# A change to a kernel

A Trainium2 kernel in raw Bass. Each change is traced through the code before it is run; then its result is given, and at the end why.

## The inputs

From the reference program:

~~~python
D_MODEL = 1024
BATCH = 1
SEQ = 256
DEPTH = 4
N_MIXERS = 3
PLE_DIM = 256
D_FF = 2816
EPS = 1e-6
HG_HEADS = 8
HG_DK = D_MODEL // HG_HEADS
HG_DV = D_MODEL // HG_HEADS
HG_CHUNK = 64
ML_HEADS = 4
ML_DQK = D_MODEL // 2 // ML_HEADS
ML_DV = D_MODEL // ML_HEADS
ML_CHUNK = 64
ML_GATE_CAP = 15.0
SW_HEADS = 16
SW_KV_HEADS = 4
SW_GROUP = SW_HEADS // SW_KV_HEADS
SW_HD = 64
WINDOW = 128
SW_BLOCK = 128
N_A = (DEPTH + 2) // 3
N_B = (DEPTH + 1) // 3
N_C = DEPTH // 3
DEPTH_2 = 1
HEAD_DIM = 64
BRANCH_WIDTH = D_MODEL // 2
A_GROUPS = ((128, 1), (512, 4), (2048, 16))
A_HEADS = BRANCH_WIDTH // HEAD_DIM
B_HEADS = BRANCH_WIDTH // HEAD_DIM
B_KV_HEADS = B_HEADS // 4
M_HEADS = 4
M_HEAD_DIM = BRANCH_WIDTH // M_HEADS
N_MEM = 256
GRID_W = 64
ROPE_THETA = 10000.0
Q_BLOCK = 128
NORM_EPS = 1e-6
NEG_INF = -1e30
N_BRANCHES = 3
A_QKV = 3 * len(A_GROUPS) * A_HEADS * HEAD_DIM
B_Q = B_HEADS * HEAD_DIM
B_KV = B_KV_HEADS * HEAD_DIM
M_Q = M_HEADS * M_HEAD_DIM
def setup_inputs(seed=0):
    out = dict(first_inputs(seed))
    for name, value in second_inputs(seed + 1).items():
        if name != "x":
            out[name + "_2"] = value
    return out
def setup_inputs(seed=0):
    import zlib
    import numpy as np
    out = dict(_drawn_inputs(seed))
    spreads = {}
    factors = {'hg_g_norm': 3.362,
     'ml_norm': 6.156,
     'sw_q_norm': 8.0,
     'sw_k_norm': 8.0,
     'sw_sinks': 117.573,
     'b_merge_2': 3.172,
     'q_norm_2': 3.883,
     'k_norm_2': 14.668,
     'g_mem_2': 9.524,
     'w_br_a_2': 3.67,
     'g_post_2': 5.481}
    for name, (base, spread) in spreads.items():
        noise = np.random.default_rng([zlib.crc32(name.encode()), seed]).standard_normal(out[name].shape)
        drawn = base * np.exp(spread * noise) if base else spread * noise
        out[name] = __import__('jax').numpy.asarray(drawn.astype(out[name].dtype))
    for name, factor in factors.items():
        out[name] = (out[name] * factor).astype(out[name].dtype)
    return out
~~~

## The kernel

This version passes the check below. Parts that the changes do not touch are left out, as marked.

~~~python
from contextlib import ExitStack
import numpy as np
import concourse.bass as bass
from concourse import mybir
F32 = mybir.dt.float32
F32R = mybir.dt.float32r
U8 = mybir.dt.uint8
ALU = mybir.AluOpType
ACT = mybir.ActivationFunctionType
AX_X = mybir.AxisListType.X
P = 128
T = 256
TB = T // P
D_MODEL = 1024
KC = D_MODEL // P
# ... lines 16 to 35 left out
UNIT = 2048
RAW = 4
SPLIT = 3
ROUND = 4
BANKS = 4
# ... lines 41 to 52 left out
    for kind, _ in phases:
# ... lines 54 to 126 left out
    for half in range(2):
# ... lines 128 to 181 left out
def constants():
    p = np.arange(P)
    ident = np.eye(P, dtype=np.float32)
    ones = np.ones((P, P), np.float32)
    halves = (p[:, None] // HD == p[None, :] // HD).astype(np.float32)
    causal = (p[:, None] <= p[None, :]).astype(np.float32)
    rot = np.zeros((P, P), np.float32)
# ... lines 189 to 244 left out
def build(nc, phases, x_t, p_t, mem_t, weights, smalls_d, c_common, c_levels, c_swa, c_second, out):
    begin = starts(phases)
    NU = begin[-1]["units"]
    with ExitStack() as ctx:
# ... lines 249 to 264 left out
        S = sb("scratch", [P, 18176])
        ps = ctx.enter_context(nc.psum_tensor("ps", [P, 8, 512], F32))
        eps = sb("eps", [P, 1])
        EPSB = eps[:, 0:1]
        ident, ones, halves, causal, rot, rot32 = (common[:, i * P:(i + 1) * P] for i in range(6))
# ... lines 270 to 273 left out
        def chunks(at, n, t=T):
# ... lines 275 to 283 left out
        x_updated = sem("x_updated")
        xg_ready = sem("xg_ready")
        squares_ready = sem("squares_ready")
        square_sum = sem("square_sum")
        sums_ready = sem("sums_ready")
        rstd_ready = sem("rstd_ready")
# ... lines 290 to 295 left out
        p_loaded = sem("p_loaded")
# ... lines 297 to 303 left out
        act_chain = sem("act_chain")
# ... lines 305 to 309 left out
        def at(i, what):
            return begin[i].get(what, 0)
# ... lines 312 to 316 left out
        def bank(e, ring=BANKS):
            return ps[:, e % ring, :]
        def norm_bank(i):
            return bank(at(i, "banks") + 3) if phases[i][0] == "ple" else ps[:, 7, :]
# ... lines 321 to 328 left out
        SQ = chunks(0, KC)
        SQ_SUM = S[:, UNIT:UNIT + T]
# ... lines 331 to 359 left out
        SW_BIAS = S[:, 7 * UNIT:7 * UNIT + 256]
        SE_QM, SE_KM = chunks(0, 4), chunks(1024, 4)
        SE_VM = S[:, 2048:3072].rearrange("p (b f) -> p b f", b=TB)
        SE_QB, SE_KB = chunks(3072, 4), chunks(4096, 2)
        SE_VB = S[:, 4608:4864].rearrange("p (b f) -> p b f", b=TB)
# ... lines 365 to 371 stand in the diff
        SE_Z = chunks(13568, 2)
        SE_P, SE_PT = S[:, 14080:15104], S[:, 15104:16128]
        SE_GATE = SE_X
        SE_MERGED, SE_Y, SE_YSQ = chunks(0, KC), chunks(2048, KC), chunks(5 * UNIT, KC)
        SE_YR = S[:, 4 * UNIT:4 * UNIT + T]
        SE_CONST = S[:, 16128:18176]
# ... lines 378 to 413 left out
        def dilated_groups(half):
            out = []
            QA, KA, VA = SE_A[half]
            for hp in range(2):
                for n in range(TB):
                    g = dict(slots=2, width=512, k0=0, scale=HD ** -0.5, scores=[], values=[], masked=True, hp=hp, n=n)
                    own_block = slice(n * P, (n + 1) * P)
                    for a, col, keys in ((0, 0, slice(0, T)), (1, 256, own_block), (2, 384, own_block)):
                        for h in range(2):
                            r, c = head_half(h), 2 * a + hp
                            g["scores"].append((512 * h + col, keys.stop - keys.start, QA[r, c, own_block], KA[r, c, keys]))
                    for h in range(2):
                        d = (2 * hp + h) * HD
                        vs = [(VA[:, b, a * 256 + d:a * 256 + d + HD], 4 * h + block_)
                              for a, b, block_ in ((0, 0, 0), (0, 1, 1), (1, n, 2), (2, n, 3))]
                        g["values"].append((head_half(h), 0, vs))
                    out.append(g)
            return out
# ... lines 432 to 437 left out
        def new_sems(tag, names):
            return {n: sem(f"{tag}_{n}") for n in names.split()}
        ATT = "scores bias exp probs turned pt out taken"
        own = []
        for i, (kind, _) in enumerate(phases):
# ... lines 443 to 449 stand in the diff
        def att_before(i, stage=0):
            g = 2 * SW_KV * sum(k == "sw" for k, _ in phases[:i])
            return g + sum((2, 4, 4, 4)[:stage])
# ... lines 453 to 457 left out
        def _(sp):
# ... lines 459 to 476 left out
        def _(pool):
# ... lines 478 to 480 left out
            pool.wait_ge(x_updated, KC)
            pool.dma_start(LEVELS_IN, c_levels).then_inc(consts_loaded, 16)
            pool.dma_start(SE_CONST, c_second).then_inc(second_consts, 16)
            for i, (kind, layer) in enumerate(phases):
                if kind == "ple":
                    pool.wait_ge(x_updated, KC * i)
                    pool.dma_start(PLE_P, p_t[layer]).then_inc(p_loaded, 16)
# ... lines 488 to 495 left out
        def _(pe):
# ... lines 497 to 501 left out
            def project(n, e, a, operand_ready=None, by=1, dn=0, de=0, ring=BANKS, besides={}):
                pe.wait_ge(weights_split, n + 1 + dn)
                pe.wait_ge(bank_read, e + 1 + BANKS - ring + de)
                for k in range(KC):
                    if k in besides:
                        besides[k]()
                    if operand_ready:
                        pe.wait_ge(operand_ready[0], operand_ready[1] + k // by + 1)
                    for half in range(2):
                        wc = slice(k * 256 + half * P, k * 256 + (half + 1) * P)
                        for j, (l, r) in enumerate(passes(n % SPLIT, a, k, wc, slice(0, T), True)):
                            last = nc.tensor.matmul(bank(e, ring)[:, half * T:(half + 1) * T], l, r,
                                                    start=(k == 0 and j == 0 and half == 0),
                                                    stop=(k == KC - 1 and j == 2), skip_group_check=True)
                last.then_inc(weights_used, 1)
# ... lines 517 to 542 left out
            def norm_sums(i):
                if i == 0:
                    pe.wait_ge(consts_loaded, 16)
# ... lines 546 to 551 stand in the diff
                    return
                nc.tensor.matmul(norm_bank(i)[:, 0:T], ones, SQ_SUM, start=True, stop=True).then_inc(sums_ready, 1)
            def token_columns(i):
                pe.wait_ge(rstd_ready, i + 1)
                for b in range(TB):
                    last = nc.tensor.matmul(norm_bank(i)[:, 256 + b:257 + b], rstd[0:1, b * P:(b + 1) * P],
                                            ones[0:1, 0:1], start=True, stop=True)
                last.then_inc(rcol_sums, 1)
            def ffn(i):
                n0, e0, h0 = at(i, "units"), at(i, "banks"), at(i, "hidden")
                x0 = KC * i
# ... lines 563 to 567 left out
                pe.wait_ge(rstd_ready, i + 1)
# ... lines 569 to 579 left out
                project(n0 + 3 * s - 1, e0 + 2 * s, XG)
                project(n0 + 3 * s, e0 + 2 * s + 1, XG)
                down(s - 1, n0 + 3 * s + 1)
                down(s, n0 + 3 * s + 2)
            def ple(i):
# ... lines 585 to 594 stand in the diff
                project(n0, e0, XG, (xg_ready, KC * i))
                project(n0 + 1, e0 + 1, XG)
                norm_sums(i)
                project(n0 + 2, e0 + 2, XG)
                token_columns(i)
                project(n0 + 3, e0 + 3, XG)
# ... lines 601 to 740 left out
            def group_steps(g0, groups):
                def scores(g):
                    if g >= len(groups):
                        return
                    pe.wait_ge(att["exp"], g0 + g)
                    if "ready" in groups[g]:
                        pe.wait_ge(*groups[g]["ready"])
                    for col, n, q, k in groups[g]["scores"]:
                        last = nc.tensor.matmul(ps[:, 3 + col // 512, col % 512:col % 512 + n], q, k, start=True, stop=True)
                    last.then_inc(att["scores"], 1)
# ... lines 751 to 773 left out
            def attention(g0, groups, bufs, read="exp", late=False):
                PR, PT = bufs
                def scores(g):
                    if g >= len(groups):
                        return
                    if g >= 2:
                        pe.wait_ge(att[read], g0 + g - 1)
                    if "ready" in groups[g]:
                        pe.wait_ge(*groups[g]["ready"])
                    for at_, n, q, k in groups[g]["scores"]:
                        at_ += 1024 * (g % 2)
                        last = nc.tensor.matmul(ps[:, at_ // 512, at_ % 512:at_ % 512 + n], q, k, start=True, stop=True)
                    last.then_inc(att["scores"], 1)
# ... lines 787 to 817 left out
            def sw(i):
                m = own[i]
                n0, e0 = at(i, "units"), at(i, "banks")
                def sums(p):
                    pe.wait_ge(m["sq"], p + 1)
                    nc.tensor.matmul(ps[:, 4 + p % 4, :], halves,
                                     SW_SQ[:, 2 * (p % 4):2 * (p % 4) + 2].rearrange("p c t -> p (c t)"),
                                     start=True, stop=True).then_inc(m["sums"], 1)
# ... lines 826 to 831 left out
                pe.wait_ge(m["rs"], 4)
# ... lines 833 to 838 left out
                attention(att_before(i), groups, ATT_SW, read="bias")
                w_out(i, n0 + 7, e0 + 7)
            def banks_clear(g):
                for what in ("bias", "exp", "pt", "taken"):
                    pe.wait_ge(att[what], g)
            def second(i):
# ... lines 845 to 854 stand in the diff
                                            start=True, stop=True)
                last.then_inc(m["memcols"], 1)
                project_tokens(n0 + 2, e0 + 2, MO)
                token_columns(i)
                project_tokens(n0 + 3, e0 + 3, MO)
                project(n0 + 4, e0 + 4, XG, (xg_ready, KC * i))
                for u in range(5, 8):
                    project(n0 + u, e0 + u, XG)
                for p in range(3):
                    pe.wait_ge(m["sq"], p + 1)
                    nc.tensor.matmul(ps[:, 5 + p, :], halves,
                                     SE_SQ[:, 2 * p:2 * p + 2].rearrange("p c t -> p (c t)"),
                                     start=True, stop=True).then_inc(m["sums"], 1)
                project(n0 + 8, e0 + 8, XG)
                project_tokens(n0 + 9, e0 + 9, XG)
                for p in range(3):
                    pe.wait_ge(m["x"], p + 1)
                    pair = (SE_QB[:, 2 * p:2 * p + 2] if p < 2 else SE_KB).rearrange("p c t -> p (c t)")
                    nc.tensor.matmul(ps[:, 5 + p, :], rot32, pair, start=True, stop=True).then_inc(m["rot"], 1)
# ... lines 874 to 877 left out
                for half in range(2):
                    u0 = 10 + 9 * half
                    groups = dilated_groups(0) if half else first
                    scores, turn, values = group_steps(att_before(i, 2 * half), groups)
                    def rotate(p):
                        r = 3 + 6 * half + p
                        pe.wait_ge(bank_read, e0 + u0 + p + 5)
                        if r > 3:
# ... lines 886 to 908 stand in the diff
                    turn(u)
                    scores(u + 1)
                banks_clear(att_before(i, 4))
                pe.wait_ge(bank_read, e0 + 34 + 4)
                n, e = n0 + 34, e0 + 34
                for br in range(3):
                    pe.wait_ge(m["mlo"], br + 1)
# ... lines 916 to 920 left out
                def square_sums(u):
                    if u == 0:
                        pe.wait_ge(m["merged"], 9)
                    pe.wait_ge(m["fsq"], u + 1)
# ... lines 925 to 931 left out
                square_sums(3).then_inc(m["fin"], 1)
            for i, (kind, _) in enumerate(phases):
                XG, MO = operands(i)
                {"ffn": ffn, "ple": ple, "hg": hg, "ml": ml, "sw": sw, "second": second}[kind](i)
        @block.scalar
        def _(act):
            def high(m, dm=0, turn=0):
                if m >= NU:
                    return
                act.wait_ge(raw_full[m % RAW], 16 * turn + 16 * (m // RAW + 1))
                if m >= SPLIT:
# ... lines 943 to 949 stand in the diff
                    besides()
                act.wait_ge(sums_ready, i + 1)
                sums = norm_bank(i)[:, 0:T]
                nc.scalar.activation(rstd[:], sums, ACT.Ln, bias=EPSB, scale=1.0 / D_MODEL).then_inc(act_chain, 1)
                chain[0] += 1
                act.wait_ge(act_chain, chain[0])
                nc.scalar.activation(rstd[:], rstd[:], ACT.Exp, scale=-0.5).then_inc(rstd_ready, 1)
            chain = [0]
            def link(ins):
                chain[0] += 1
                ins.then_inc(act_chain, 1)
                act.wait_ge(act_chain, chain[0])
            def ffn(i):
                n0, h0 = at(i, "units"), at(i, "hidden")
                norm(i, n0 + SPLIT)
                def up(j, n, dn=0, dh=0, turn=0, early=False):
                    act.wait_ge(up_scaled, h0 + j + 1 + dh)
                    nc.scalar.activation(FFN_T[:, 2 + j % 2], FFN_T[:, j % 2], ACT.Silu).then_inc(silu_ready, 1)
                    if not early:
                        high(n + SPLIT, dn, turn)
# ... lines 970 to 973 left out
                high(n0 + 4 + SPLIT)
# ... lines 975 to 980 stand in the diff
                        up(2 * s, n0 + 3 * s - 1, 3 * ROUND * it, 2 * ROUND * it, turn)
                        up(2 * s + 1, n0 + 3 * s, 3 * ROUND * it, 2 * ROUND * it, turn)
                        high(n0 + 3 * s + 1 + SPLIT, 3 * ROUND * it, turn)
# ... lines 984 to 986 left out
                high(n0 + 3 * s + 1 + SPLIT)
# ... lines 988 to 994 stand in the diff
                    act.wait_ge(bank_read, e0 + u + 5)
                    pair = PLE_T[:, 2 * u:2 * u + 2]
# ... lines 997 to 1005 stand in the diff
                        high(unit + u + SPLIT)
                    act.wait_ge(bank_read, e + u + 5)
                    pair = value[:, 2 * u:2 * u + 2]
                    nc.scalar.activation(pair, pair, func).then_inc(m["gate"], 1)
# ... lines 1010 to 1015 left out
            def hg(i):
                m = own[i]
                n0, e0 = at(i, "units"), at(i, "banks")
                if phases[i][1] > 0:
                    act.wait_ge(m["lbdiff"], 1)
                    nc.scalar.activation(tiny[:, 16:48], tiny[:, 16:48], ACT.Exp).then_inc(m["lbexp"], 1)
# ... lines 1022 to 1045 left out
                def gate(u):
# ... lines 1047 to 1119 left out
            def group_steps(g0, groups):
                def exps(g):
                    if g >= len(groups):
                        return
                    G = groups[g]
                    t = tiny[:, 32 * (g % 3):32 * (g % 3) + 32]
                    act.wait_ge(att["bias"], g0 + g + 1)
                    act.wait_ge(att["turned"], g0 + g)
                    scores = ps[:, 3:5, :].rearrange("p b t -> p (b t)")
                    for s in range(G["slots"]):
                        part = slice(s * G["width"], (s + 1) * G["width"])
                        p = SE_P[:, part]
                        last = nc.scalar.activation(p, p if "masked" in G else scores[:, part], ACT.Exp, bias=t[:, 4 + s:5 + s],
                                                    scale=G["scale"], accum_out=t[:, 8 + s:9 + s])
                    last.then_inc(att["exp"], 1)
                def copies(g):
                    if g >= len(groups):
                        return
                    act.wait_ge(att["turned"], g0 + g + 1)
                    act.wait_ge(att["out"], g0 + g)
                    nc.scalar.copy(SE_PT, ps[:, 5:7, :].rearrange("p b t -> p (b t)")).then_inc(att["pt"], 1)
                return exps, copies
            def attention(g0, groups, bufs, sinks=False, from_psum=False):
                PR, PT = bufs
                def exps(g):
                    if g == len(groups):
                        return
                    G = groups[g]
                    t = tiny[:, 32 * (g % 3):32 * (g % 3) + 32]
                    act.wait_ge(att["bias"], g0 + g + 1)
                    if from_psum and g >= len(PR):
                        act.wait_ge(att["turned"], g0 + g - len(PR) + 1)
                    if sinks:
                        nc.scalar.activation(t[:, 12:16], t[:, 12:16], ACT.Exp, scale=G["scale"])
                    for s in range(G["slots"]):
                        p = PR[g % len(PR)][:, s * G["width"] + G["k0"]:(s + 1) * G["width"]]
                        src = ps[:, 2 * (g % 2) + s // 2, (s % 2) * 256:(s % 2 + 1) * 256] if from_psum else p
                        last = nc.scalar.activation(p, src, ACT.Exp, bias=t[:, 4 + s:5 + s], scale=G["scale"],
                                                    accum_out=t[:, 8 + s:9 + s])
                    last.then_inc(att["exp"], 1)
# ... lines 1160 to 1171 left out
            def sw(i):
# ... lines 1173 to 1175 left out
                def roots(p0, p1):
                    for p in range(p0, p1):
                        act.wait_ge(m["sums"], p + 1)
# ... lines 1179 to 1182 left out
                    for p in range(p0, p1):
                        r = SW_SQ[:, 2 * (p % 4):2 * (p % 4) + 2]
                        nc.scalar.activation(r, r, ACT.Exp, scale=-0.5).then_inc(m["rs"], 1)
                for u in range(6):
# ... lines 1187 to 1189 left out
                    nc.scalar.activation(SW_SQ[:, 2 * (u % 4):2 * (u % 4) + 2], sw_pair(u),
                                         ACT.Square).then_inc(m["sq"], 1)
# ... lines 1192 to 1197 left out
                attention(att_before(i), quad_groups(SW_QK, SW_QK[:, 8:12], SW_V, SW_KV, True), ATT_SW, sinks=True)
                for u in range(4):
                    act.wait_ge(att["taken"], att_before(i) + 2 * u + 2)
                    nc.scalar.copy(mo_hi[:, 2 * u:2 * u + 2], SW_O[:, 2 * u:2 * u + 2]).then_inc(mo_high, 1)
                for u in range(4):
                    high(n0 + 7 + u + SPLIT)
# ... lines 1204 to 1214 stand in the diff
                    act.wait_ge(bank_read, e0 + 4 + p + 5)
                    pair = SE_QB[:, 2 * p:2 * p + 2] if p < 2 else SE_KB
                    nc.scalar.activation(SE_SQ[:, 2 * p:2 * p + 2], pair, ACT.Square).then_inc(m["sq"], 1)
                    high(n0 + 4 + p + SPLIT)
                high(n0 + 7 + SPLIT)
                for p in range(3):
                    act.wait_ge(m["sums"], p + 1)
                    ins = nc.scalar.activation(SE_SQ[:, 2 * p:2 * p + 2].rearrange("p c t -> p (c t)"), ps[:, 5 + p, :],
                                               ACT.Ln, bias=EPSB, scale=1.0 / HD)
                link(ins)
                for p in range(3):
                    r = SE_SQ[:, 2 * p:2 * p + 2]
                    nc.scalar.activation(r, r, ACT.Exp, scale=-0.5).then_inc(m["rs"], 1)
                high(n0 + 8 + SPLIT)
# ... lines 1229 to 1241 stand in the diff
                    s, c = 4 * (br % 2), 4 * BRANCHES[br]
                    act.wait_ge(m["gated"], 2 * br + 2)
                    nc.scalar.copy(mo_hi[:, s:s + 4], SE_O[:, c:c + 4]).then_inc(m["mhi"], 1)
                for u in range(6):
                    high(n0 + 28 + u + SPLIT)
                    act.wait_ge(bank_read, e0 + 28 + u + 5)
                    t = SE_GATE[u % 2]
                    nc.scalar.activation(t, t, ACT.Silu).then_inc(m["gate"], 1)
# ... lines 1250 to 1254 left out
                for br in range(3):
# ... lines 1256 to 1259 left out
                    for u in range(4):
# ... lines 1261 to 1265 left out
                        ins.then_inc(m["merge"], 1)
# ... lines 1267 to 1269 left out
                        if br == 2:
                            act.wait_ge(m["merged"], 8 + u + 1)
                            nc.scalar.copy(mo_hi[:, 2 * u:2 * u + 2],
                                           SE_MERGED[:, 2 * u:2 * u + 2]).then_inc(m["high"], 1)
# ... lines 1274 to 1276 left out
                for u in range(4):
                    act.wait_ge(bank_read, e + u + 5)
                    nc.scalar.activation(SE_YSQ[:, 2 * u:2 * u + 2], SE_Y[:, 2 * u:2 * u + 2],
                                         ACT.Square).then_inc(m["fsq"], 1)
# ... lines 1281 to 1291 left out
        def _(dve):
            chain = [0]
            def link(ins):
                chain[0] += 1
                ins.then_inc(dve_chain, 1)
                dve.wait_ge(dve_chain, chain[0])
            V = nc.vector
            def low(m, dm=0):
                if m >= NU:
                    return
                dve.wait_ge(weights_hi, m + 1 + dm)
                V.tensor_tensor(w_lo[:, m % SPLIT, :], raw[:, m % RAW, :], w_hi[:, m % SPLIT, :].bitcast(F32),
                                ALU.subtract).then_inc(weights_split, 1)
# ... lines 1305 to 1308 left out
            def sum_chunks(v, out):
                link(V.tensor_tensor(v[:, 0:4], v[:, 0:4], v[:, 4:8], ALU.add))
                link(V.tensor_tensor(v[:, 0:2], v[:, 0:2], v[:, 2:4], ALU.add))
                return V.tensor_tensor(out, v[:, 0], v[:, 1], ALU.add)
            def norm(i, early, besides=None):
                dve.wait_ge(squares_ready, i + 1)
                sum_chunks(SQ, SQ_SUM).then_inc(square_sum, 1)
                low(early)
                if besides:
                    besides()
                dve.wait_ge(rstd_ready, i + 1)
# ... lines 1320 to 1332 left out
            def next_operand(i, c0, n):
                if i + 1 == nphase:
                    return
                g = next_gain(i + 1)
                xg_hi, xg_lo = operands(i + 1)[0]
                for two in range(c0, c0 + n, 2):
                    for c in (two, two + 1):
                        V.tensor_scalar(xg_hi[:, c], x[:, c], gain(g, c), None, ALU.mult).then_inc(x_updated, 1)
                    for c in (two, two + 1):
                        dve.wait_ge(x_updated, KC * (i + 1) + c + 1)
                        V.scalar_tensor_tensor(xg_lo[:, c], x[:, c], gain(g, c), xg_hi[:, c].bitcast(F32), ALU.mult,
                                               ALU.subtract).then_inc(xg_ready, 1)
# ... lines 1345 to 1356 left out
            def ffn(i):
# ... lines 1358 to 1377 left out
                    dve.wait_ge(consts_loaded, 32)
                    link(V.tensor_copy(levels[:], LEVELS_IN))
# ... lines 1380 to 1385 stand in the diff
                        up(2 * s + 1, n0 + 3 * s, 3 * ROUND * it, 2 * ROUND * it)
                        low(n0 + 3 * s + 1 + SPLIT, 3 * ROUND * it)
# ... lines 1388 to 1391 left out
                for u in range(4):
                    if u < 3:
                        dve.wait_ge(acc_ready, at(i, "acc") + u + 1)
                    else:
                        dve.wait_ge(weights_used, n0 + HCH + STEPS)
                    two = x[:, 2 * u:2 * u + 2]
# ... lines 1398 to 1400 left out
            second_lows = []
            def ple(i):
                n0, e0 = at(i, "units"), at(i, "banks")
                to_second = phases[i + 1:i + 2] == [("second", 0)]
                norm(i, n0 + SPLIT, (lambda: memory_operand(i, 0, 4)) if to_second else None)
                def gated(u):
# ... lines 1407 to 1413 stand in the diff
                        next_operand(i, 2 * (u - 1), 2)
                    if 0 < u < 3 and to_second:
                        memory_operand(i, 2 + 2 * u, 2)
# ... lines 1417 to 1430 stand in the diff
                    dve.wait_ge(p_loaded, 16 * (at(i, "ple") + 2))
                    dve.wait_ge(weights_used, at(i, "units") + 1)
                for c in range(c0, c0 + n):
                    V.tensor_scalar(mo_hi[:, c], SE_MEM[:, c], gain(S_GMEM, c), None, ALU.mult).then_inc(ready["memhi"], 1)
                for c in range(c0, c0 + n):
                    dve.wait_ge(ready["memhi"], c + 1)
                    V.scalar_tensor_tensor(mo_lo[:, c], SE_MEM[:, c], gain(S_GMEM, c), mo_hi[:, c].bitcast(F32),
                                           ALU.mult, ALU.subtract).then_inc(ready["memready"], 1)
            def tail(i, m, unit, e, gate, value):
# ... lines 1440 to 1443 left out
                for u in range(4):
# ... lines 1445 to 1450 left out
                    dve.wait_ge(m["gate"], u + 1)
# ... lines 1452 to 1455 left out
            def residual(i, unit, e):
                for u in range(4):
                    dve.wait_ge(weights_used, unit + u + 1)
                    two = x[:, 2 * u:2 * u + 2]
                    V.tensor_tensor(two, two, pair(e + u), ALU.add).then_inc(bank_read, 1)
# ... lines 1461 to 1489 left out
            def hg(i):
# ... lines 1491 to 1494 left out
                for u in range(4):
                    if u == 2:
                        columns(i)
                    two = slice(2 * u, 2 * u + 2)
# ... lines 1499 to 1539 left out
                def normalise(p):
                    two = slice(2 * p, 2 * p + 2)
# ... lines 1542 to 1545 left out
                def multiply_gate(p):
                    two = slice(2 * p, 2 * p + 2)
# ... lines 1548 to 1555 left out
                def gate(u):
# ... lines 1557 to 1614 left out
            def ml(i):
# ... lines 1616 to 1669 left out
                for p in range(2):
                    two = slice(2 * p, 2 * p + 2)
# ... lines 1672 to 1681 left out
            def group_steps(g0, groups, place):
                def stats(g):
                    return tiny[:, 32 * (g % 3):32 * (g % 3) + 32]
                def logits(g):
                    if g >= len(groups):
                        return
                    G, t = groups[g], stats(g)
                    n = G["slots"]
                    src = ps[:, 3:5, :].rearrange("p b t -> p (b t)").rearrange("p (s k) -> p s k", s=n)
                    dve.wait_ge(att["scores"], g0 + g + 1)
                    if "masked" in G:
                        dve.wait_ge(att["turned"], g0 + g)
                        masked = SE_P.rearrange("p (s k) -> p s k", s=n)
                        mask = SE_MASK[:, G["n"], :].unsqueeze(1).broadcast_to([P, n, 512])
                        link(V.tensor_tensor(masked, src, mask, ALU.add))
                        src = masked
                    link(V.tensor_reduce(t[:, 0:n], src, AX_X, ALU.max))
                    V.tensor_scalar(t[:, 4:4 + n], t[:, 0:n], -G["scale"], None, ALU.mult).then_inc(att["bias"], 1)
                def probs(g):
                    if g >= len(groups):
                        return
                    G, t = groups[g], stats(g)
                    n, w = G["slots"], G["width"]
                    dve.wait_ge(att["exp"], g0 + g + 1)
                    link(V.reciprocal(t[:, 16:16 + n], t[:, 8:8 + n]))
                    for s in range(n):
                        p = SE_P[:, s * w:(s + 1) * w]
                        ins = V.tensor_scalar(p, p, t[:, 16 + s:17 + s], None, ALU.mult)
                    ins.then_inc(att["probs"], 1)
# ... lines 1711 to 1717 left out
            def attention(g0, groups, bufs, out, bias=None, sinks=False, besides={}):
                PR = bufs[0]
                def logits(g):
# ... lines 1721 to 1738 left out
                        link(V.scalar_tensor_tensor(mx, sink, 1.0 / G["scale"], mx, ALU.mult, ALU.max))
                        V.scalar_tensor_tensor(sx, sink, 1.0 / G["scale"], mx, ALU.mult, ALU.subtract)
                    V.tensor_scalar(t[:, 4:4 + n], t[:, 0:n], -G["scale"], None, ALU.mult).then_inc(att["bias"], 1)
                def probs(g):
                    G = groups[g]
                    t = tiny[:, 32 * (g % 3):32 * (g % 3) + 32]
                    n, w, k0 = G["slots"], G["width"], G["k0"]
                    dve.wait_ge(att["exp"], g0 + g + 1)
                    if sinks:
                        link(V.tensor_tensor(t[:, 8:8 + n], t[:, 8:8 + n], t[:, 12:12 + n], ALU.add))
                    link(V.reciprocal(t[:, 16:16 + n], t[:, 8:8 + n]))
                    for s in range(n):
                        p = PR[g % len(PR)][:, s * w + k0:(s + 1) * w]
                        ins = V.tensor_scalar(p, p, t[:, 16 + s:17 + s], None, ALU.mult)
                    ins.then_inc(att["probs"], 1)
# ... lines 1754 to 1773 left out
            def sw(i):
# ... lines 1775 to 1783 left out
                def roots(p):
                    dve.wait_ge(m["rs"], p + 1)
# ... lines 1786 to 1801 left out
                attention(att_before(i), quad_groups(SW_QK, SW_QK[:, 8:12], SW_V, SW_KV, True), ATT_SW,
                          lambda G: (SW_O[:, 2 * G["kv"]:2 * G["kv"] + 2, G["n"] * P:(G["n"] + 1) * P], slice(0, P), 2),
                          bias=alibi, sinks=True, besides={-1: lambda: (roots(4), roots(5))})
# ... lines 1805 to 1807 left out
                                    mo_hi[:, 2 * u:2 * u + 2].bitcast(F32), ALU.subtract).then_inc(mo_ready, 1)
                residual(i, n0 + 7, e0 + 7)
# ... lines 1810 to 1816 stand in the diff
                    V.tensor_tensor(SE_KM[:, 2 * u:2 * u + 2], pair(e0 + u), row(SE_RMEM, 2), ALU.mult).then_inc(bank_read, 1)
                    if u:
                        low(n0 + u + SPLIT)
                dve.wait_ge(m["memcols"], 1)
# ... lines 1821 to 1826 stand in the diff
                B = [SE_QB[:, 0:2], SE_QB[:, 2:4], SE_KB]
                for p in range(3):
# ... lines 1829 to 1832 left out
                for p in range(3):
                    dve.wait_ge(m["rs"], p + 1)
# ... lines 1835 to 1843 left out
                def rope(r, src, dst):
                    V.tensor_tensor(dst, src, row(COS, 2), ALU.mult)
                    dve.wait_ge(m["rot"], r + 1)
                    link(V.tensor_tensor(SE_Z, pair(2, True), row(SIN, 2), ALU.mult))
                    V.tensor_tensor(dst, dst, SE_Z, ALU.add).then_inc(m["roped"], 1)
                Z = [SE_O[:, 2 * p:2 * p + 2] for p in range(3)]
                def rope_sines():
                    for p in range(3):
                        dve.wait_ge(m["rot"], p + 1)
                        V.tensor_tensor(Z[p], pair(5 + p, True), row(SIN2, 2), ALU.mult)
                def rope_rest(p):
# ... lines 1855 to 1857 left out
                    V.tensor_tensor(B[p], B[p], Z[p], ALU.add).then_inc(m["roped"], 1)
# ... lines 1859 to 1864 left out
                for half in range(2):
                    u0 = 10 + 9 * half
                    QA, KA, VA = SE_A[half]
                    if half:
# ... lines 1869 to 1878 stand in the diff
                            scale(n, e, SE_X[u % 2], ring=2)
                        else:
# ... lines 1881 to 1885 left out
                        logits(u + 1)
                        if u == 0 and not half:
# ... lines 1888 to 1895 stand in the diff
                    c = 4 * BRANCHES[br]
# ... lines 1897 to 1904 stand in the diff
                    scale(n0 + 28 + u, e0 + 28 + u, t, ring=2)
                    take(u - 1)
                    low(n0 + 28 + u + SPLIT)
                    logits(u + 1)
                    dve.wait_ge(m["gate"], u + 1)
                    V.tensor_tensor(SE_O[:, c:c + 2], SE_O[:, c:c + 2], t, ALU.mult).then_inc(m["gated"], 1)
# ... lines 1911 to 1914 left out
                for br in range(3):
# ... lines 1916 to 1919 left out
                    for u in range(4):
                        t, two = SE_GATE[u % 2], SE_MERGED[:, 2 * u:2 * u + 2]
                        scale(n + 2 + u, e + u, t)
                        dve.wait_ge(m["merge"], 4 * br + u + 1)
                        if br == 0:
                            V.tensor_tensor(two, t, pair(4 + u, True), ALU.mult).then_inc(m["merged"], 1)
                        else:
                            link(V.tensor_tensor(t, t, pair(4 + u, True), ALU.mult))
                            V.tensor_tensor(two, two, t, ALU.add).then_inc(m["merged"], 1)
# ... lines 1929 to 1931 left out
                        if br == 2:
                            dve.wait_ge(m["high"], u + 1)
# ... lines 1934 to 1942 left out
                dve.wait_ge(m["frs"], 1)
# ... lines 1944 to 1979 left out
~~~

## The check

Each version is built for the chip and then run in the instruction-level simulator with its race detector on. The run must end, and the outputs must be finite and agree with the reference within bounds. A version can fail by a data race, a semaphore race, a deadlock, NaN or inf, wrong values, a read of memory that it has not written, or a refusal by the build. The simulator fills memory that was never written with NaN and refuses most reads of bytes that still belong to an earlier tile.

## Change 1, to the kernel above

~~~diff
--- before.py
+++ after.py
@@ -365,7 +365,7 @@
         SE_A = [(chunks(a, 6), chunks(a + 1536, 6), S[:, a + 3072:a + 4608].rearrange("p (b f) -> p b f", b=TB))
                 for a in (7936, 0)]
         SE_O = chunks(4864, 12)
-        SE_MSUM, SE_RMEM = S[:, 4864:5120], S[:, 5120:5376]
+        SE_MSUM, SE_RMEM = S[:, 13568:13824], S[:, 13824:14080]
         SE_MEM, SE_MSQ = chunks(4 * UNIT, KC), chunks(5 * UNIT, KC)
         SE_SQ = chunks(4 * UNIT, 6)
         SE_X = [chunks(12544 + i * 512, 2) for i in range(2)]
@@ -443,7 +443,7 @@
             names = {"hg": "lbdiff lbexp sig forget qsilu qk diag level masked copied o sq sums logs rs gate prod",
                      "ml": "wif gates lin soft row cols ucol bcast arg exp scores w num den guard gexp nrm h sq sums rs done gate prod",
                      "sw": "sq sums rs qk",
-                     "second": "memhi memready memsq memsum memsums memrs memcols sq sums rs x rot roped gate gated mhi mlo merge merged high low fsq fin frs"
+                     "second": "xfinal memhi memready memsq memsum memsums memrs memcols sq sums rs x rot roped gate gated mhi mlo merge merged high low fsq fin frs"
                      }.get(kind, "")
             own.append(new_sems(f"{kind}{i}", names) if names else {})
         att = new_sems("att", ATT)
@@ -546,6 +546,10 @@
                 if phases[i][0] == "ple":
                     pe.wait_ge(bank_read, at(i, "banks") + 4)
                 pe.wait_ge(square_sum, i + 1)
+                if phases[i + 1:i + 2] == [("second", 0)]:
+                    pe.wait_ge(own[i + 1]["memsum"], 1)
+                    nc.tensor.matmul(norm_bank(i)[:, T:2 * T], ones, SE_MSUM, start=True,
+                                     stop=True).then_inc(own[i + 1]["memsums"], 1)
                 if phases[i][0] == "second":
                     nc.tensor.matmul(in_order(norm_bank(i)[:, 0:T]), ones, token_order(SQ_SUM),
                                      start=True, stop=True).then_inc(sums_ready, 1)
@@ -585,10 +589,12 @@
                 n0, e0, x0 = at(i, "units"), at(i, "banks"), KC * i
                 pe.wait_ge(p_ready, at(i, "ple") + 1)
                 rows(n0, MO, 4, True, True, cleared=(x_updated, x0 + 1, 2))
-                project(n0 + 1, e0, XG, (xg_ready, x0), besides={4: lambda: norm_sums(i)})
+                project(n0 + 1, e0, XG, (xg_ready, x0), besides={6: lambda: norm_sums(i)})
                 project(n0 + 2, e0 + 1, XG)
                 project(n0 + 3, e0 + 2, XG)
                 pe.wait_ge(rstd_ready, i + 1)
+                if phases[i + 1:i + 2] == [("second", 0)]:
+                    pe.wait_ge(own[i + 1]["memrs"], 1)
                 project(n0 + 4, e0 + 3, XG)
             def mixer_head(i):
                 n0, e0 = at(i, "units"), at(i, "banks")
@@ -845,10 +851,7 @@
                 m = own[i]
                 n0, e0 = at(i, "units"), at(i, "banks")
                 project(n0, e0, MO, (m["memready"], 0))
-                pe.wait_ge(m["memsum"], 1)
-                nc.tensor.matmul(ps[:, 4, 0:T], ones, SE_MSUM, start=True, stop=True).then_inc(m["memsums"], 1)
-                project(n0 + 1, e0 + 1, MO)
-                norm_sums(i)
+                project(n0 + 1, e0 + 1, MO, besides={4: lambda: norm_sums(i)})
                 pe.wait_ge(m["memrs"], 1)
                 for b in range(TB):
                     last = nc.tensor.matmul(ps[:, 4, T + b:T + b + 1], SE_RMEM[0:1, b * P:(b + 1) * P], ones[0:1, 0:1],
@@ -886,23 +889,24 @@
                             pe.wait_ge(m["roped"], r)
                         nc.tensor.matmul(ps[:, 2, :], rot, SE_X[p % 2].rearrange("p c t -> p (c t)"),
                                          start=True, stop=True).then_inc(m["rot"], 1)
-                    if half:
-                        pe.wait_ge(m["roped"], 9)
-                    scores(0)
+                    if not half:
+                        scores(0)
+                    first_scores = group_steps(att_before(i, 2 + half), dilated_groups(half))[0]
                     for u in range(9):
                         n, e = n0 + u0 + u, e0 + u0 + u
                         if u < 6:
                             project(n, e, XG, ring=2)
                         else:
                             project_tokens(n, e, XG, ring=2)
+                        if u == 7:
+                            pe.wait_ge(m["roped"], 9 + 6 * half)
+                            first_scores(0)
                         if 0 < u < 7:
                             rotate(u - 1)
                         values(u - 1)
                         turn(u)
                         scores(u + 1)
                 scores, turn, values = group_steps(att_before(i, 3), dilated_groups(1))
-                pe.wait_ge(m["roped"], 15)
-                scores(0)
                 for u in range(6):
                     project(n0 + 28 + u, e0 + 28 + u, XG, ring=2)
                     values(u - 1)
@@ -943,7 +947,10 @@
                     act.wait_ge(weights_used, m + 1 - SPLIT + dm)
                 nc.scalar.copy(w_hi[:, m % SPLIT, :], raw[:, m % RAW, :]).then_inc(weights_hi, 1)
             def norm(i, early, besides=None):
-                act.wait_ge(x_updated, KC * (i + 1))
+                if phases[i][0] == "second":
+                    act.wait_ge(own[i]["xfinal"], 1)
+                else:
+                    act.wait_ge(x_updated, KC * (i + 1))
                 nc.scalar.activation(SQ, x[:], ACT.Square).then_inc(squares_ready, 1)
                 high(early)
                 if besides:
@@ -975,6 +982,9 @@
                 if i + 1 < nphase and phases[i + 1][0] == "ple":
                     act.wait_ge(p_loaded, 16 * (at(i, "ple") + 1))
                     nc.scalar.copy(mo_hi[:, 4:6], PLE_P).then_inc(p_hi_ready, 1)
+                if phases[i + 2:i + 3] == [("second", 0)]:
+                    act.wait_ge(p_loaded, 16 * (at(i, "ple") + 2))
+                    nc.scalar.activation(SE_MSQ, SE_MEM, ACT.Square).then_inc(own[i + 2]["memsq"], 1)
                 with act.Fori(0, (STEPS - 3) // ROUND) as it:
                     for s in range(2, 2 + ROUND):
                         turn = 3 * ROUND // RAW * it
@@ -988,7 +998,13 @@
                 high(n0 + 3 * s + 2 + SPLIT)
             def ple(i):
                 n0, e0 = at(i, "units"), at(i, "banks")
-                norm(i, n0 + SPLIT)
+                def memory_log():
+                    act.wait_ge(own[i + 1]["memsums"], 1)
+                    link(nc.scalar.activation(SE_RMEM, norm_bank(i)[:, T:2 * T], ACT.Ln, bias=EPSB, scale=1.0 / D_MODEL))
+                to_second = phases[i + 1:i + 2] == [("second", 0)]
+                norm(i, n0 + SPLIT, memory_log if to_second else None)
+                if to_second:
+                    nc.scalar.activation(SE_RMEM, SE_RMEM, ACT.Exp, scale=-0.5).then_inc(own[i + 1]["memrs"], 1)
                 for u in range(4):
                     if u < 3:
                         high(n0 + 1 + u + SPLIT)
@@ -997,9 +1013,6 @@
                     nc.scalar.activation(pair, pair, ACT.Sigmoid).then_inc(ple_gate, 1)
                     if u == 3:
                         high(n0 + 1 + u + SPLIT)
-                    if u == 1 and phases[i + 1:i + 2] == [("second", 0)]:
-                        act.wait_ge(p_loaded, 16 * (at(i, "ple") + 2))
-                        nc.scalar.activation(SE_MSQ, SE_MEM, ACT.Square).then_inc(own[i + 1]["memsq"], 1)
             def gates_out(i, m, unit, e, value, func):
                 for u in range(4):
                     if u < 3:
@@ -1204,11 +1217,7 @@
             def second(i):
                 m = own[i]
                 n0, e0 = at(i, "units"), at(i, "banks")
-                def memory_root():
-                    act.wait_ge(m["memsums"], 1)
-                    link(nc.scalar.activation(SE_RMEM, ps[:, 4, 0:T], ACT.Ln, bias=EPSB, scale=1.0 / D_MODEL))
-                    nc.scalar.activation(SE_RMEM, SE_RMEM, ACT.Exp, scale=-0.5).then_inc(m["memrs"], 1)
-                norm(i, n0 + SPLIT, memory_root)
+                norm(i, n0 + SPLIT)
                 for u in range(1, 4):
                     high(n0 + u + SPLIT)
                 for p in range(3):
@@ -1229,13 +1238,15 @@
                 high(n0 + 9 + SPLIT)
                 for half in range(2):
                     exps, copies = group_steps(att_before(i, 2 * half), dilated_groups(0) if half else memory_and_b())
-                    exps(0)
+                    if not half:
+                        exps(0)
                     for u in range(9):
                         high(n0 + 10 + 9 * half + u + SPLIT)
                         copies(u)
                         exps(u + 1)
+                        if u == 7:
+                            group_steps(att_before(i, 2 + half), dilated_groups(half))[0](0)
                 exps, copies = group_steps(att_before(i, 3), dilated_groups(1))
-                exps(0)
                 def fill(br):
                     if br == 2:
                         act.wait_ge(weights_used, n0 + 36)
@@ -1380,6 +1391,9 @@
                 if i + 1 < nphase and phases[i + 1][0] == "ple":
                     dve.wait_ge(p_hi_ready, at(i, "ple") + 1)
                     V.tensor_tensor(mo_lo[:, 4:6], PLE_P, mo_hi[:, 4:6].bitcast(F32), ALU.subtract).then_inc(p_ready, 1)
+                if phases[i + 2:i + 3] == [("second", 0)]:
+                    dve.wait_ge(own[i + 2]["memsq"], 1)
+                    sum_chunks(SE_MSQ, SE_MSUM).then_inc(own[i + 2]["memsum"], 1)
                 with dve.Fori(0, (STEPS - 3) // ROUND) as it:
                     for s in range(2, 2 + ROUND):
                         up(2 * s, n0 + 3 * s - 1, 3 * ROUND * it, 2 * ROUND * it)
@@ -1407,7 +1421,12 @@
                     dve.wait_ge(ple_gate, 4 * at(i, "ple") + u + 1)
                     two = PLE_T[:, 2 * u:2 * u + 2]
                     link(V.tensor_tensor(two, two, pair(4 + u, True), ALU.mult))
-                    link(V.tensor_tensor(x[:, 2 * u:2 * u + 2], x[:, 2 * u:2 * u + 2], two, ALU.add))
+                    added = V.tensor_tensor(x[:, 2 * u:2 * u + 2], x[:, 2 * u:2 * u + 2], two, ALU.add)
+                    if u == 3 and to_second:
+                        added.then_inc(own[i + 1]["xfinal"], 1)
+                        dve.wait_ge(own[i + 1]["xfinal"], 1)
+                    else:
+                        link(added)
                 for u in range(4):
                     scale(n0 + 1 + u, e0 + u, PLE_T[:, 2 * u:2 * u + 2])
                     if u and not to_second:
@@ -1417,14 +1436,11 @@
                     if u < 3:
                         low(n0 + 1 + u + SPLIT)
                     gated(u)
-                    if u == 2 and to_second:
-                        dve.wait_ge(own[i + 1]["memsq"], 1)
-                        sum_chunks(SE_MSQ, SE_MSUM).then_inc(own[i + 1]["memsum"], 1)
-                if not to_second:
-                    next_operand(i, 6, 2)
                 if to_second:
                     second_lows.append(operand_parts(i))
-                low(n0 + 4 + SPLIT)
+                else:
+                    next_operand(i, 6, 2)
+                    low(n0 + 4 + SPLIT)
             def memory_operand(i, c0, n):
                 ready = own[i + 1]
                 if c0 == 0:
@@ -1810,7 +1826,11 @@
             def second(i):
                 m = own[i]
                 n0, e0 = at(i, "units"), at(i, "banks")
-                norm(i, n0 + SPLIT, second_lows[0])
+                dve.wait_ge(squares_ready, i + 1)
+                sum_chunks(SQ, SQ_SUM).then_inc(square_sum, 1)
+                low(n0 + 2)
+                low(n0 + SPLIT)
+                second_lows[0]()
                 dve.wait_ge(m["memrs"], 1)
                 for u in range(2):
                     dve.wait_ge(weights_used, n0 + u + 1)
@@ -1821,6 +1841,7 @@
                 link(V.tensor_copy(rcol[:, 2:4], ps[:, 4, T:T + 2]))
                 for u in range(2, 4):
                     if u == 3:
+                        dve.wait_ge(rstd_ready, i + 1)
                         columns(i)
                     scale_tokens(n0 + u, e0 + u, SE_VM[:, :, 256 * (u - 2):256 * (u - 1)], 2)
                     low(n0 + u + SPLIT)
@@ -1869,10 +1890,11 @@
                         logits, probs, take = group_steps(att_before(i, 2), dilated_groups(0), place_a(0))
                     else:
                         logits, probs, take = group_steps(att_before(i, 0), memory_and_b(), place)
-                    logits(0)
+                    next_logits, next_probs, _ = group_steps(att_before(i, 2 + half), dilated_groups(half), None)
                     if not half:
+                        logits(0)
                         rope_sines()
-                    probs(0)
+                        probs(0)
                     for u in range(9):
                         n, e = n0 + u0 + u, e0 + u0 + u
                         if u < 6:
@@ -1888,8 +1910,12 @@
                             rope_rest(0)
                             rope_rest(1)
                             rope_rest(2)
+                        if u == 7:
+                            next_logits(0)
                         low(n + SPLIT)
                         probs(u + 1)
+                        if u == 7:
+                            next_probs(0)
                 def fill(br):
                     s = 4 * (br % 2)
                     dve.wait_ge(m["mhi"], br + 1)
@@ -1897,8 +1923,6 @@
                     V.tensor_tensor(mo_lo[:, s:s + 4], SE_O[:, c:c + 4], mo_hi[:, s:s + 4].bitcast(F32),
                                     ALU.subtract).then_inc(m["mlo"], 1)
                 logits, probs, take = group_steps(att_before(i, 3), dilated_groups(1), place_a(1))
-                logits(0)
-                probs(0)
                 for u in range(6):
                     t = SE_GATE[u % 2]
                     c = 4 * BRANCHES[u // 2] + 2 * (u % 2)
~~~

### Trace

1. The hunks in order:
- SE_MSUM/SE_RMEM move to S[13568:13824] and S[13824:14080].
- A new semaphore `xfinal` is added.
- `norm_sums` of the ple before second gains a matmul into norm_bank[:, T:2T], incrementing `memsums`.
- PE ple: besides key 4 becomes 6, and a `memrs` wait precedes unit n0+4.
- PE second: the memsum matmul goes, and norm_sums moves to k=4 of unit n0+1.
- PE halves: the next set's first scores move to u=7.
- ACT norm of second waits `xfinal`.
- The memory square moves into ffn, and the memory log and root into ple.
- ACT exps(0) of the next set moves to u=7.
- DVE: the memory sum moves to ffn, the last x add increments `xfinal`, low(n0+4+SPLIT) moves into second, a `rstd_ready` wait is placed at u==3, and next_logits/next_probs are placed at u=7.

2. Does the new scratch place collide in second? SE_Z is 13568..14080, exactly both buffers. SE_Z is first written by DVE `rope`. DVE itself reads SE_RMEM as a row. PE reads SE_RMEM[0:1] for the token columns, and DVE passes `dve.wait_ge(m["memcols"], 1)` before rope. SE_MSUM was read by PE before `memsums`, upstream of `memrs`, which DVE waits. Inside second this is ordered. FFN_T, PLE_T and the memory DMA are left out, so their overlap with 10240..12288 or 13568..14080 cannot be traced.

3. Who writes the memory operands before their first read? ACT in ffn waits p_loaded 16*(at+2), the same number that ple used, then squares SE_MEM and increments memsq. DVE waits memsq 1, sums, and increments memsum. PE waits memsum 1. The pool lines that issue the memory load are left out, so whether the load can arrive in ffn is not decided here. On the printed lines the chain is complete.

4. Is `xfinal` enough for ACT? gated(0..2) adds are linked, and gated(3) increments xfinal on completion, after which DVE waits for it. All eight x chunks are final at 1. The square writes SQ at 0..2048. Its last reader, the ple sum, finished before square_sum, then sums_ready, which ACT already waited for. SQ_SUM is rewritten after DVE waited the ple rstd_ready, so PE's read is over. That closes.

5. Is a weight unit lost? ple has five units, so second's n0 is ple's n0+5. The removed low(n0+4+3) is unit ple+7 = second+2. Now low(n0+2) does it, then low(n0+3). Unit second+1 is split by u=2 in ple (1+2+3=6). ACT high(second+3) waits weights_used n0+1, i.e. project(n0), which needs memready 8: 4+2+2 operands from ple. PE project(n0+1) at k=4 waits square_sum, which DVE gives before either low. No cycle. The moved rstd wait at u==3 precedes columns(i), while PE token_columns stands before project_tokens(n0+3), so this advances too.

6. Does the early start of the next attention set deadlock or overwrite? Stages are (2,4,4,4), so att_before gives offsets 0, 6 and 10. Half 0 has 6 groups: scores up to u=4, turn(5) at u=5, values(5) at u=6. At u=7 PE waits roped 9, with rotations r=3..8 all issued by u=6, and first_scores(0) waits exp 6. DVE next_logits(0) waits turned 6 before writing SE_P. ACT exps(0) waits bias 7, and next_probs waits exp 7. ACT first does high(u=7), which needs only unit u=7 used. Half 1 has 4 groups: offset 10, exp 10 and roped 15. The stats slot is 0: group 3 of half 1 had it too, but its probs ran at u=2. At u=0 of the next loop turn(0) and scores(1) follow as before, with scores(0) not repeated. That closes. V columns are read only by values, which come after.

7. Is the ple norm bank free for two sums? It is bank e0+3. `pe.wait_ge(bank_read, at(i, "banks") + 4)` says that unit e0-1 was read out. project(e0+3) waits rstd_ready and memrs, so both ACT reads end before it. The second start=True clears only bits of the bank, not the data at T:2T, and nothing accumulates there. Values survive.

8. What holds between the two sums? PE runs:
matmul(norm_bank(i)[:, T:2T], ...).then_inc(memsums), then directly matmul(norm_bank(i)[:, 0:T], ones, SQ_SUM).then_inc(sums_ready).
ACT runs Square, high(n0+SPLIT), then memory_log: `act.wait_ge(own[i + 1]["memsums"], 1)` and an Ln reading norm_bank(i)[:, T:2T]. Only afterwards does it wait sums_ready. So the Ln read is released by the first matmul alone, while the second matmul writes columns 0..255 of the same 2 KiB bank on all 128 partitions. The columns are disjoint but the bank is the same.

9. Does some other wait separate them? ACT's high(n0+3) waits weights_used n0+1, the rows unit, which PE finished before it reached k=6 of n0+1. Thus ACT normally stands at memsums already. PE waits nothing between the matmuls: memsum and square_sum come before both. Neither the write nor the read waits for the other. The Trainium skill's page "PSUM — Partial Sum Buffer" states that a TensorE write and a ScalarE read of one bank and quadrant at once collide even at disjoint columns, and asks for guarding by bank.

10. Did the earlier arrangement have this? The old memory sum lay in bank 4, the norm sum in bank 7, and project(n0+1) used the ring banks 0..3. The old Ln read of bank 4 therefore had no concurrent PE write there: the later write at ps[:, 4, T+b] waited memrs. The sharing of one bank is new.

11. The ACT chain: Ln of memory is linked, then the norm's own Ln increments the same chain, and Exp on SE_RMEM runs after. Counts stay consistent.

12. Weighing: the semaphores advance, values appear intact, and the attention prefetch closes. What stands is the PE write to bank e0+3 beside the ACT read of that bank, unordered on every schedule and likely overlapping in time. A bank conflict is the forecast; the remaining doubt is how finely accesses are compared and the left-out scratch and DMA lines.

Verdict before the run: it fails with a data race (chance of passing: 37 in 100).

### Result

The version failed with a data race.

~~~text
PsumBankConflict: PSUM bank conflict (core 0): Activation READ(ps) and the earlier PE WRITE(ps) both use PSUM bank 2, partitions 0-31, and nothing orders them: the earlier instruction is PE instruction #17253 and engine Activation is only synchronized with PE instructions through #17252.
Prior Instruction I-14102 :  PE Matmult out=[dt.float32@ps_set+1024:[[4096, 128], [1, 256]]] in=[dt.float32@scratch_set+2048:[[18176, 128], [1, 256]], dt.float32@common_set+128:[[1280, 128], [1, 128]]] start_tensor_calc=True stop_tensor_calc=True tile_size=(128, 128) tile_position=(0, 0)  update:S[sums_ready]++1
Current Instruction I-19690 : ACT Activation wait:S[second16_memsums]>=1 out=[dt.float32@scratch_set+13824:[[18176, 128], [1, 256]]] in=[dt.float32@ps_set+1280:[[4096, 128], [1, 256]], dt.float32@eps_set:[[1, 128], [1, 1]], 0.0009765625, 0] func=ActivationFunctionType.Ln  update:S[act_chain]++1
~~~

## Trying a fix

Step 8 found it: the Activation Ln is released by `memsums`, PE through #17252, while #17253, which raises `sums_ready`, writes the other half of bank 2. The repair must order that write before the Ln; `memory_log` is where the missing wait belongs.

~~~diff
--- before.py
+++ after.py
@@ -1001,4 +1001,5 @@
                 def memory_log():
                     act.wait_ge(own[i + 1]["memsums"], 1)
+                    act.wait_ge(sums_ready, i + 1)
                     link(nc.scalar.activation(SE_RMEM, norm_bank(i)[:, T:2 * T], ACT.Ln, bias=EPSB, scale=1.0 / D_MODEL))
                 to_second = phases[i + 1:i + 2] == [("second", 0)]
~~~

The Ln now starts after both matmuls, and `project(n0 + 4, e0 + 3, XG)` still waits `rstd_ready` and `memrs`, so no PE write meets either ACT read. `norm` waits for the same `sums_ready` count right afterwards, and PE needs nothing from the Ln before giving it, so no cycle appears. No count changes. The doubt is a second fault later in `second`: the prefetched attention groups, or an overlap of scratch with left-out buffers. Chance of passing: 72 in 100.

The patched version passed the check.

The pass confirms that waiting for `sums_ready` before the Ln orders the pair and leaves no other fault that this check finds; the patched version was not run on a chip. It cures the fault and gives up only the overlap of the Ln with the norm-sum matmul. The memory sum, square and root stay where the change put them. The try says that the repair must order the write before the Ln, which is too strict: ordering the write after the Ln would also separate the pair. Issuing the SE_MSUM matmul last in `norm_sums`, so that `memsums` follows both writes, would be another repair. Both are untested.

## Why change 1 failed

The deciding rule is that two engines are kept apart per PSUM bank and quadrant, not per column. It comes from the Trainium skill's page "PSUM — Partial Sum Buffer" and from the message. Before the change, separate banks protected these lines: the memory sum had bank 4 and second's norm sum bank 7. By that page a run on a chip can be harmed: if the write and the read overlap in time, they raise `PSUM_COLLISION`, and the colliding read mostly returns wrong data.

The trace in hindsight. Step 8 decided it, with step 9 finding no other ordering. Steps 2 and 3 left open the overlap with FFN_T and PLE_T and the timing of the memory load, because those lines are left out. The patched version keeps that layout and order, so its pass settles them for this check only. The same pass supports the closures of steps 5, 6 and 7. Step 12's doubt about how finely accesses are compared is settled for this pair: the check compares two engines' PSUM accesses by bank and quadrant, not by column, since it reported two disjoint column ranges.

To carry over. When a change puts two matmul results in one PSUM bank and quadrant with separate semaphores, check that every write there is ordered before or after each read by another engine, not just the matmul that writes the columns being read.
